# Two-layer transformer trunk with mixed token mixers and product-key expert lookup

A Trainium2 kernel in raw Bass, and a series of changes to it. Each change is traced through the code, then its result is given.

The kernel runs eight steps, two layers of four 128-token chunks, and keeps the whole activation `x` in SBUF. For each step a `front` of 30 stages normalises, projects through weight pieces in `wr`, runs dilated attention, stick-breaking attention, a gated unit and a short convolution, then picks 16 expert rows for each of eight heads. GpSimd gathers the chosen `u` and `v` rows into the slots of `ring`; VectorE takes dot products with the `u` rows, and TensorE sums the `v` rows into `psY` through diagonal weights made by ScalarE. The `front` of the next step is spread over the row loop of the current one on ScalarE, TensorE and VectorE. Named semaphores with counts worked out from the step, head and row order the engines, and `link` orders dependent instructions on one engine.

## The inputs

The reference program's inputs, by name, type and shape:

~~~text
x: float32 [1, 512, 1024]
g_mix_norm: float32 [2, 1024]
w_in: float32 [2, 1024, 2816]
w_sgu: float32 [2, 4, 128, 128]
b_sgu: float32 [2, 4, 128]
g_sgu_v: float32 [2, 256]
g_q_dil: float32 [2, 64]
g_k_dil: float32 [2, 64]
conv_w: float32 [2, 3, 256]
g_q_sb: float32 [2, 64]
g_k_sb: float32 [2, 64]
g_head_out: float32 [2, 1024]
w_out: float32 [2, 1024, 1024]
g_ffn_norm: float32 [2, 1024]
w_peer_q: float32 [2, 1024, 2048]
peer_sub_keys: float32 [2, 8, 2, 128, 128]
peer_u: float32 [2, 16384, 1024]
peer_v: float32 [2, 16384, 1024]
~~~

## The kernel

This version passes the check below.

~~~python
from contextlib import ExitStack
import numpy as np
import concourse.bass as bass
from concourse import mybir
F32 = mybir.dt.float32
U32 = mybir.dt.uint32
I32 = mybir.dt.int32
ALU = mybir.AluOpType
ACT = mybir.ActivationFunctionType
AX = mybir.AxisListType
P = 128
D = 1024
SEQ = 512
DEPTH = 2
NC = SEQ // P
STEPS = DEPTH * NC
KD = D // P
H, HD = 4, 64
MW = H * HD
PW = 256
N_IN, N_OUT, N_Q = 11, D // PW, 8
PIECES = N_IN + N_OUT + N_Q
PH, TOPK = 8, 16
SLOTS = PH * TOPK
HEADS = STEPS * PH
EPS = 1e-6
NEG = -1e30
LOWEST = -3.0e38
GELU_C = 2.0 * 0.7978845608028654
GELU_A = 0.044715
EXP_CAP = 80.0
IN_ORDER = [2, 3, 8, 9, 4, 10, 0, 1, 5, 6, 7]
DV, BV, SU, SV, CB = 4, 5, 6, 7, 8
NB = 12
NW = 3
ND = 4
BATCHES = 13
(ST_NORM1, ST_IN, ST_QK, ST_DIL, ST_SB, ST_SBPV, ST_SGU, ST_CONV, ST_CAT, ST_OUT, ST_NORM2, ST_TOPK, STAGES) = \
    (0, 1, 7, 8, 12, 16, 17, 18, 19, 20, 21, 22, 30)
SLOTS_PER_STAGE = 4
C_ID, C_TRI, C_ONE, C_BIAS = 0, P, 2 * P, 3 * P
C_MULT = C_BIAS + H * SEQ
C_STRICT = C_MULT + SEQ
C_NEG = C_STRICT + P
C_TRIL = C_NEG + P
C_IOTA = C_TRIL + P
C_EPS = C_IOTA + TOPK
C_WIDTH = C_EPS + 1
def constants():
    c = np.zeros((P, C_WIDTH), np.float32)
    row, col = np.arange(P)[:, None], np.arange(P)[None, :]
    c[:, C_ID:C_ID + P] = row == col
    c[:, C_TRI:C_TRI + P] = row >= col
    c[:, C_ONE:C_ONE + P] = 1.0
    delta = row + (NC - 1) * P - np.arange(SEQ)[None, :]
    mult = ((delta >= 0) & (delta <= 128)).astype(np.float32) + ((delta >= 0) & (delta % 4 == 0)) \
        + ((delta >= 0) & (delta % 16 == 0))
    for h in range(H):
        slope = np.float32(2.0 ** (-8.0 * (h + 1) / H))
        c[:, C_BIAS + h * SEQ:C_BIAS + (h + 1) * SEQ] = np.where(mult > 0, -slope * delta, NEG)
    c[:, C_MULT:C_MULT + SEQ] = mult
    c[:, C_STRICT:C_STRICT + P] = row < col
    c[:, C_NEG:C_NEG + P] = np.where(row < col, 0.0, NEG)
    c[:, C_TRIL:C_TRIL + P] = row <= col
    c[:, C_IOTA:C_IOTA + TOPK] = np.arange(TOPK)
    c[:, C_EPS] = EPS
    return c
def gather_plan():
    plan = []
    for J in range(HEADS + 1):
        for k in range(TOPK):
            if J < HEADS:
                plan.append(("u", J, k))
            if J >= 1:
                plan.append(("v", J - 1, k))
    return plan
def trunk(nc, x_in, cst_in, w_in, w_out, w_q, subkeys, w_sgu, b_sgu, conv_w, g_mix, g_head, g_ffn,
          g_sgu, g_qd, g_kd, g_qs, g_ks, *rest):
    tables_u, tables_v, out = rest[:DEPTH], rest[DEPTH:2 * DEPTH], rest[2 * DEPTH]
    plan = gather_plan()
    at = {g: q for q, g in enumerate(plan)}
    with ExitStack() as ctx:
        def sb(name, shape, dt=F32):
            return ctx.enter_context(nc.sbuf_tensor(name, shape, dt))
        def ps(name, shape):
            return ctx.enter_context(nc.psum_tensor(name, shape, F32))
        def sem(name):
            return ctx.enter_context(nc.semaphore(name))
        x = sb("x", [P, NC, D])
        ring = sb("ring", [P, NB, D])
        wr = sb("wr", [P, NW, KD, PW])
        cst = sb("cst", [P, C_WIDTH])
        gains = sb("gains", [P, 3, D])
        g64 = sb("g64", [P, 4, HD])
        gsv = sb("gsv", [P, MW])
        sgw = sb("sgw", [P, H, P])
        sgb = sb("sgb", [P, H])
        cvw = sb("cvw", [P, 2, 3])
        sub = sb("sub", [P, 2 * PH, P])
        hn = sb("hn", [P, D])
        hT = sb("hT", [P, KD, P])
        htok = sb("htok", [P, 2, D])
        tm = sb("tm", [P, 6, MW])
        fm = sb("fm", [P, 3, 2, P])
        vd = sb("vd", [P, NC, MW])
        vs = sb("vs", [P, NC, MW])
        kdT = sb("kdT", [P, 2, SEQ])
        ksT = sb("ksT", [P, 2, SEQ])
        qdT = sb("qdT", [P, 2, P])
        qsT = sb("qsT", [P, 2, P])
        sq = hn
        cat = sb("cat", [P, 4, MW])
        prob = sb("prob", [P, 2, SEQ])
        probT = sb("probT", [P, 2, SEQ])
        zs, soft = prob, probT
        later = sb("later", [P, SEQ])
        stick = sb("stick", [P, NC, SEQ])
        yc = sb("yc", [P, 2, P + 2])
        cv = sb("cv", [P, 2, P])
        ss = sb("ss", [P, 16])
        rs = sb("rs", [P, 16])
        nt = sb("nt", [P, 2, 16])
        nmax = sb("nmax", [P, H])
        den = sb("den", [P, H])
        rden = sb("rden", [P, H])
        qT = sb("qT", [P, 2, 2, P])
        sc = sb("sc", [P, 2, 2, P])
        sc2 = sb("sc2", [P, 2 * P])
        sv = sb("sv", [P, 2, TOPK])
        si = sb("si", [P, 2, TOPK], U32)
        sif = sb("sif", [P, 2, TOPK])
        cand = sb("cand", [P, TOPK, TOPK])
        top = sb("top", [P, TOPK])
        pos = sb("pos", [P, 3, TOPK], U32)
        posf = sb("posf", [P, 2, TOPK])
        hot = sb("hot", [P, TOPK, TOPK])
        pick = sb("pick", [P, 2, TOPK])
        idx = sb("idx", [P, 2, SLOTS], I32)
        gate = sb("gate", [P, 2, SLOTS])
        gsum = sb("gsum", [P, 2])
        adot = sb("adot", [P, SLOTS])
        gl = sb("gl", [P, TOPK])
        gle = sb("gle", [P, TOPK])
        wgt = sb("wgt", [P, 2, TOPK])
        diag = sb("diag", [P, ND, P])
        psY = ps("psY", [P, D])
        psP = ps("psP", [P, 2, 512])
        psT = ps("psT", [P, 2, 512])
        psS = ps("psS", [P, 512])
        psO = ps("psO", [P, 512])
        ident = cst[:, C_ID:C_ID + P]
        one = cst[:, C_ONE:C_ONE + 1]
        eps = cst[:, C_EPS:C_EPS + 1]
        s_cst = sem("s_cst")
        s_x = [sem(f"s_x{c}") for c in range(NC)]
        s_par = sem("params_loaded")
        w_landed = [sem(f"w_landed{i}") for i in range(NW)]
        g_landed = [sem(f"g_landed{i}") for i in range(NB)]
        piece_used = sem("piece_used")
        piece_ready = sem("piece_ready")
        psp_act = sem("psp_act")
        psp_dve = sem("psp_dve")
        tp_ready = sem("tp_ready")
        tp_taken = sem("tp_taken")
        sumsq = sem("sumsq")
        rough = sem("rough")
        normed = sem("normed")
        qk_done = sem("qk_done")
        scored = sem("scored")
        biased = sem("biased")
        expd = sem("expd")
        weighed = sem("weighed")
        dil_out = sem("dil_out")
        z_half = sem("z_half")
        z_ready = sem("z_ready")
        z_taken = sem("z_taken")
        softed = sem("softed")
        sum_ready = sem("sum_ready")
        lesser = sem("lesser")
        sticked = sem("sticked")
        sb_out = sem("sb_out")
        pso_free = sem("pso_free")
        gated = sem("gated")
        gelu_e = sem("gelu_e")
        sgu_in = sem("sgu_in")
        sgu_out = sem("sgu_out")
        conv_done = sem("conv_done")
        cat_sq = sem("cat_sq")
        x_mixed = sem("x_mixed")
        s_scores = sem("s_scores")
        s_taken = sem("s_taken")
        topped = sem("topped")
        top_exp = sem("top_exp")
        head_done = sem("head_done")
        dotted = sem("dotted")
        a_exp_in = sem("a_exp_in")
        a_exp = sem("a_exp")
        w_ready = sem("w_ready")
        diag_ready = sem("diag_ready")
        v_used = sem("v_used")
        x_done = sem("x_done")
        s_out = sem("s_out")
        dve_chain, act_chain = sem("dve_chain"), sem("act_chain")
        def uses_before(s):
            return sum(t % NC + 1 for t in range(s))
        def pso_use(s, n):
            return uses_before(s) + 3 * s + n
        def psp_freed(G):
            s, i = divmod(G, PIECES)
            d = N_OUT * s + min(max(i + 1 - N_IN, 0), N_OUT)
            if N_IN <= i < N_IN + N_OUT:
                return psp_dve, d
            return psp_act, (PIECES - N_OUT) * s + (i + 1 if i < N_IN else i + 1 - N_OUT)
        block = ctx.enter_context(nc.Block())
        @block.sync
        def _(sp):
            sp.dma_start(cst[:], cst_in).then_inc(s_cst, 16)
            for c in range(NC):
                sp.dma_start(x[:, c], x_in[c * P:(c + 1) * P]).then_inc(s_x[c], 16)
            for s in range(STEPS):
                l, c = divmod(s, NC)
                if c == 0:
                    if l:
                        sp.wait_ge(head_done, PH * s)
                    for i, g in enumerate((g_mix, g_head, g_ffn)):
                        sp.dma_start(gains[:, i], g[l].partition_broadcast(P)).then_inc(s_par, 16)
                    for i, g in enumerate((g_qd, g_kd, g_qs, g_ks)):
                        sp.dma_start(g64[:, i], g[l].partition_broadcast(P)).then_inc(s_par, 16)
                    sp.dma_start(gsv[:], g_sgu[l].partition_broadcast(P)).then_inc(s_par, 16)
                    for t, src in ((sgw, w_sgu), (sgb, b_sgu), (cvw, conv_w), (sub, subkeys)):
                        sp.dma_start(t[:], src[l]).then_inc(s_par, 16)
                for i in range(PIECES):
                    G = PIECES * s + i
                    if G >= NW:
                        sp.wait_ge(piece_used, G - NW + 1)
                    src = w_in[l, i] if i < N_IN else w_out[l, i - N_IN] if i < N_IN + N_OUT else w_q[l, i - N_IN - N_OUT]
                    sp.dma_start(wr[:, G % NW], src).then_inc(w_landed[G % NW], 16)
            for c in range(NC):
                sp.wait_ge(x_done, STEPS - NC + c + 1)
                sp.dma_start(out[c * P:(c + 1) * P], x[:, c]).then_inc(s_out, 16)
            sp.wait_ge(s_out, 16 * NC)
        N_PAR = 12 * 16
        @block.gpsimd
        def _(pool):
            for q, (kind, J, k) in enumerate(plan):
                s, h = divmod(J, PH)
                if kind == "u" and k == 0:
                    pool.wait_ge(head_done, J + 1)
                if q >= NB:
                    k0, J0, i0 = plan[q - NB]
                    pool.wait_ge(dotted if k0 == "u" else v_used, TOPK * J0 + i0 + 1)
                table = (tables_u if kind == "u" else tables_v)[s // NC]
                n = h * TOPK + k
                pool.indirect_dma_start(out=ring[:, q % NB], out_offset=None, in_=table,
                                        in_offset=bass.IndirectOffsetOnAxis(ap=idx[:, s % 2, n:n + 1], axis=0)
                                        ).then_inc(g_landed[q % NB], 16)
        def landed(eng, g):
            q = at[g]
            eng.wait_ge(g_landed[q % NB], 16 * (q // NB + 1))
        @block.scalar
        def _(act):
            made = [0]
            def link(ins):
                made[0] += 1
                ins.then_inc(act_chain, 1)
                act.wait_ge(act_chain, made[0])
            def rough_rsqrt(n, width, terms):
                act.wait_ge(sumsq, n)
                if n >= 2:
                    act.wait_ge(rough, n - 1)
                link(nc.scalar.activation(rs[:, :width], ss[:, :width], ACT.Ln, bias=eps, scale=1.0 / terms))
                nc.scalar.activation(rs[:, :width], rs[:, :width], ACT.Exp, scale=-0.5).then_inc(rough, 1)
            def take_batch(b, dst, width=512):
                act.wait_ge(tp_ready, b + 1)
                nc.scalar.activation(dst, psT[:, b % 2, :width], ACT.Copy).then_inc(tp_taken, 1)
            def row_sumsq(s):
                l, c = divmod(s, NC)
                link(nc.scalar.activation(sq[:], x[:, c], ACT.Square, accum_out=ss[:, 0:1]))
                act.sem_inc(sumsq, 1)
            def take_hT(b, count):
                if b:
                    act.wait_ge(piece_used, count)
                for i in range(2):
                    take_batch(b + i, hT[:, 4 * i:4 * i + 4].rearrange("p a b -> p (a b)"))
            def front(s, stage):
                l, c = divmod(s, NC)
                n = 5 * s
                B = BATCHES * s
                if stage in (ST_NORM1, ST_SGU, ST_NORM2):
                    b = B + {ST_NORM1: 0, ST_SGU: 4, ST_NORM2: 11}[stage]
                    if b:
                        act.wait_ge(tp_ready, b)
                if stage == ST_NORM1:
                    act.wait_ge(s_cst, 16)
                    act.wait_ge(s_x[c], 16)
                    if l:
                        act.wait_ge(x_done, s - NC + 1)
                    if s:
                        act.wait_ge(normed, 3 * s)
                    row_sumsq(s)
                    rough_rsqrt(n + 1, 1, D)
                    take_hT(B, PIECES * s)
                elif ST_IN <= stage < ST_QK:
                    for i in range(2 * (stage - ST_IN), min(2 * (stage - ST_IN) + 2, N_IN)):
                        G = PIECES * s + i
                        act.wait_ge(piece_ready, G + 1)
                        src = psP[:, G % 2, :PW]
                        if i == 0 and s:
                            act.wait_ge(cat_sq, s)
                        if i < 4:
                            dst = tm[:, i]
                        elif i in (DV, BV):
                            dst = (vd if i == DV else vs)[:, c]
                            if l:
                                act.wait_ge(sb_out, s)
                        elif i in (SU, SV):
                            dst = tm[:, 4 + i - SU]
                        else:
                            dst = fm[:, i - CB].rearrange("p a b -> p (a b)")
                        nc.scalar.activation(dst, src, ACT.Copy).then_inc(psp_act, 1)
                elif stage == ST_QK:
                    link(nc.scalar.activation(sq[:], tm[:, 0:4].rearrange("p a b -> p (a b)"), ACT.Square))
                    act.sem_inc(gated, 1)
                    rough_rsqrt(n + 2, 16, HD)
                    for i, (dq, dk) in enumerate(((qdT, kdT), (qsT, ksT))):
                        act.wait_ge(tp_ready, B + 2 + i + 1)
                        v = psT[:, (B + 2 + i) % 2].rearrange("p (a b) -> p a b", a=4)
                        nc.scalar.activation(dq[:], v[:, 0:2], ACT.Copy)
                        nc.scalar.activation(dk[:, :, c * P:(c + 1) * P], v[:, 2:4], ACT.Copy).then_inc(tp_taken, 1)
                elif ST_DIL <= stage < ST_SB:
                    h, w = stage - ST_DIL, (c + 1) * P
                    act.wait_ge(biased, H * s + h + 1)
                    nc.scalar.activation(prob[:, h % 2, :w], prob[:, h % 2, :w], ACT.Exp,
                                         bias=nmax[:, h:h + 1]).then_inc(expd, 1)
                    if h >= 2:
                        act.wait_ge(dil_out, H * s + h - 1)
                    take_batch(B + 4 + h, probT[:, h % 2, :w], w)
                elif ST_SB <= stage < ST_SBPV:
                    i = stage - ST_SB
                    if i > c:
                        return
                    u = uses_before(s) + i
                    act.wait_ge(z_ready, u + 1)
                    if i == 0:
                        act.wait_ge(dil_out, H * (s + 1))
                    if i >= 2:
                        act.wait_ge(sticked, u - 1)
                        act.wait_ge(lesser, u - 1)
                        act.wait_ge(sum_ready, u - 1)
                    link(nc.scalar.activation(soft[:, u % 2], psS[:], ACT.Abs))
                    nc.scalar.activation(zs[:, u % 2], psS[:], ACT.Copy)
                    link(nc.scalar.activation(soft[:, u % 2], soft[:, u % 2], ACT.Exp, scale=-1.0))
                    nc.scalar.activation(soft[:, u % 2], soft[:, u % 2], ACT.Ln, bias=one).then_inc(z_taken, 1)
                    act.wait_ge(lesser, u + 1)
                    if s:
                        act.wait_ge(sb_out, s)
                    nc.scalar.activation(stick[:, c - i], zs[:, u % 2], ACT.Exp).then_inc(sticked, 1)
                elif stage == ST_SGU:
                    act.wait_ge(gated, 3 * s + 2)
                    nc.scalar.activation(sq[:, :2 * MW], sq[:, :2 * MW], ACT.Exp).then_inc(gelu_e, 1)
                    act.wait_ge(gated, 3 * s + 3)
                    link(nc.scalar.activation(sq[:, :MW], tm[:, 5], ACT.Square))
                    act.sem_inc(gelu_e, 1)
                    rough_rsqrt(n + 3, 4, HD)
                elif stage == ST_CONV:
                    take_batch(B + 8, cat[:, 2], MW)
                elif stage == ST_CAT:
                    act.wait_ge(cat_sq, s + 1)
                    link(nc.scalar.activation(sq[:], cat[:].rearrange("p a b -> p (a b)"), ACT.Square))
                    act.sem_inc(gelu_e, 1)
                    rough_rsqrt(n + 4, 16, HD)
                elif stage == ST_OUT:
                    take_hT(B + 9, PIECES * s + N_IN)
                elif stage == ST_NORM2:
                    act.wait_ge(x_mixed, s + 1)
                    row_sumsq(s)
                    rough_rsqrt(n + 5, 1, D)
                    take_hT(B + 11, PIECES * s + N_IN + N_OUT)
                elif stage >= ST_TOPK:
                    h = stage - ST_TOPK
                    T = PH * s + h
                    G = PIECES * s + N_IN + N_OUT + h
                    act.wait_ge(piece_ready, G + 1)
                    if T >= 2:
                        act.wait_ge(s_scores, T - 1)
                        act.wait_ge(head_done, T - 1)
                    nc.scalar.activation(qT[:, T % 2].rearrange("p a b -> p (a b)"), psP[:, G % 2, :PW],
                                         ACT.Copy).then_inc(psp_act, 1)
                    act.wait_ge(s_scores, T + 1)
                    nc.scalar.activation(sc[:, T % 2].rearrange("p a b -> p (a b)"), psS[:, :2 * P],
                                         ACT.Copy).then_inc(s_taken, 1)
                    act.wait_ge(topped, T + 1)
                    nc.scalar.activation(gate[:, s % 2, h * TOPK:(h + 1) * TOPK], top[:], ACT.Exp,
                                         accum_out=gsum[:, 0:1]).then_inc(top_exp, 1)
            for stage in range(STAGES):
                front(0, stage)
            for J in range(HEADS + 1):
                for k in range(TOPK):
                    if J >= 1:
                        m = TOPK * (J - 1) + k
                        if k == 0:
                            act.wait_ge(w_ready, J)
                        if m >= ND:
                            act.wait_ge(v_used, m - ND + 1)
                        nc.scalar.activation(diag[:, m % ND], ident, ACT.Copy,
                                             scale=wgt[:, (J - 1) % 2, k:k + 1]).then_inc(diag_ready, 1)
                    slot = J % PH * TOPK + k
                    if J + PH < HEADS and slot % SLOTS_PER_STAGE == 0 and slot // SLOTS_PER_STAGE < STAGES:
                        front(J // PH + 1, slot // SLOTS_PER_STAGE)
                if J < HEADS:
                    act.wait_ge(a_exp_in, J + 1)
                    nc.scalar.activation(gle[:], gle[:], ACT.Exp).then_inc(a_exp, 1)
        @block.tensor
        def _(pe):
            def transposes(b, srcs):
                if b >= 2:
                    pe.wait_ge(tp_taken, b - 1)
                for i, src in enumerate(srcs):
                    last = nc.tensor.transpose(psT[:, b % 2, i * P:(i + 1) * P], src, ident)
                last.then_inc(tp_ready, 1)
            def project(s, i):
                G = PIECES * s + i
                pe.wait_ge(w_landed[G % NW], 16 * (G // NW + 1))
                if G >= 2:
                    pe.wait_ge(*psp_freed(G - 2))
                w = wr[:, G % NW]
                if CB <= i < N_IN or i >= N_IN + N_OUT:
                    for b in range(2):
                        for k in range(KD):
                            last = nc.tensor.matmul(psP[:, G % 2, b * P:(b + 1) * P], w[:, k, b * P:(b + 1) * P],
                                                    hT[:, k], start=(k == 0), stop=(k == KD - 1))
                else:
                    for k in range(KD):
                        last = nc.tensor.matmul(psP[:, G % 2, :PW], hT[:, k], w[:, k], start=(k == 0), stop=(k == KD - 1))
                last.then_inc(piece_ready, 1)
                pe.wait_ge(piece_ready, G + 1)
                pe.sem_inc(piece_used, 1)
            def score(s, h):
                l, c = divmod(s, NC)
                if h == 0:
                    pe.wait_ge(tp_taken, BATCHES * s + 4)
                    if s:
                        pe.wait_ge(s_taken, PH * s)
                else:
                    pe.wait_ge(biased, H * s + h)
                r = slice(HD * (h % 2), HD * (h % 2) + HD)
                nc.tensor.matmul(psS[:, :(c + 1) * P], qdT[r, h // 2], kdT[r, h // 2, :(c + 1) * P],
                                 start=True, stop=True).then_inc(scored, 1)
            def logits(s, i):
                l, c = divmod(s, NC)
                u = uses_before(s) + i
                if i == 0:
                    pe.wait_ge(biased, H * (s + 1))
                else:
                    pe.wait_ge(z_taken, u)
                kc = c - i
                for h in (0, 2, 1, 3):
                    if h == 1:
                        last.then_inc(z_half, 1)
                        pe.wait_ge(z_half, u + 1)
                    r = slice(HD * (h % 2), HD * (h % 2) + HD)
                    last = nc.tensor.matmul(psS[:, h * P:(h + 1) * P], ksT[r, h // 2, kc * P:(kc + 1) * P],
                                            qsT[r, h // 2], start=True, stop=True)
                last.then_inc(z_ready, 1)
            def pso_wait(s, n):
                if pso_use(s, n):
                    pe.wait_ge(pso_free, pso_use(s, n))
            def front(s, stage):
                l, c = divmod(s, NC)
                B = BATCHES * s
                if stage in (ST_NORM1, ST_OUT, ST_NORM2):
                    n, b = {ST_NORM1: (1, 0), ST_OUT: (2, 9), ST_NORM2: (3, 11)}[stage]
                    pe.wait_ge(normed, 3 * s + n)
                    for i in range(2):
                        transposes(B + b + i, [hn[:, (4 * i + j) * P:(4 * i + j + 1) * P] for j in range(4)])
                    pe.wait_ge(tp_taken, B + b + 2)
                    if stage == ST_OUT:
                        for i in range(N_OUT):
                            project(s, N_IN + i)
                elif ST_IN <= stage < ST_QK:
                    for i in range(2 * (stage - ST_IN), min(2 * (stage - ST_IN) + 2, N_IN)):
                        project(s, i)
                elif stage == ST_QK:
                    pe.wait_ge(qk_done, s + 1)
                    for i in range(2):
                        transposes(B + 2 + i, [hn[:, (4 * i + j) * P:(4 * i + j + 1) * P] for j in range(4)])
                elif ST_DIL <= stage < ST_SB:
                    h = stage - ST_DIL
                    if h == 0:
                        score(s, 0)
                    if h + 1 < H:
                        score(s, h + 1)
                    pe.wait_ge(weighed, H * s + h + 1)
                    transposes(B + 4 + h, [prob[:, h % 2, j * P:(j + 1) * P] for j in range(c + 1)])
                    pe.wait_ge(tp_taken, B + 4 + h + 1)
                    if h == 0:
                        pso_wait(s, 0)
                    for j in range(c + 1):
                        last = nc.tensor.matmul(psO[:, h * HD:(h + 1) * HD], probT[:, h % 2, j * P:(j + 1) * P],
                                                vd[:, j, h * HD:(h + 1) * HD], start=(j == 0), stop=(j == c))
                    last.then_inc(dil_out, 1)
                elif ST_SB <= stage < ST_SBPV:
                    i = stage - ST_SB
                    if i > c:
                        return
                    u = uses_before(s) + i
                    if i == 0:
                        logits(s, 0)
                    if i < c:
                        logits(s, i + 1)
                    pe.wait_ge(softed, u + 1)
                    pso_wait(s, 1 + i)
                    last = nc.tensor.matmul(psO[:], cst[:, C_TRI:C_TRI + P], soft[:, u % 2], start=True, stop=(i == 0))
                    if i:
                        last = nc.tensor.matmul(psO[:], cst[:, C_ONE:C_ONE + P], later[:], start=False, stop=True)
                    last.then_inc(sum_ready, 1)
                elif stage == ST_SBPV:
                    pe.wait_ge(sticked, uses_before(s + 1))
                    pso_wait(s, c + 2)
                    for h in range(H):
                        for j in range(c + 1):
                            last = nc.tensor.matmul(psO[:, h * HD:(h + 1) * HD], stick[:, j, h * P:(h + 1) * P],
                                                    vs[:, j, h * HD:(h + 1) * HD], start=(j == 0), stop=(j == c))
                    last.then_inc(sb_out, 1)
                elif stage == ST_SGU:
                    pe.wait_ge(sgu_in, s + 1)
                    pso_wait(s, c + 3)
                    for h in range(H):
                        last = nc.tensor.matmul(psO[:, h * HD:(h + 1) * HD], sgw[:, h], tm[:, 5, h * HD:(h + 1) * HD],
                                                start=True, stop=True)
                    last.then_inc(sgu_out, 1)
                elif stage == ST_CONV:
                    pe.wait_ge(conv_done, s + 1)
                    transposes(B + 8, [cv[:, 0], cv[:, 1]])
                elif stage >= ST_TOPK:
                    h = stage - ST_TOPK
                    T = PH * s + h
                    project(s, N_IN + N_OUT + h)
                    pe.wait_ge(*psp_freed(PIECES * s + N_IN + N_OUT + h))
                    if h == 0:
                        pe.wait_ge(z_taken, uses_before(s + 1))
                    else:
                        pe.wait_ge(s_taken, T)
                    for b in range(2):
                        last = nc.tensor.matmul(psS[:, b * P:(b + 1) * P], qT[:, T % 2, b], sub[:, 2 * h + b],
                                                start=True, stop=True)
                    last.then_inc(s_scores, 1)
            pe.wait_ge(s_cst, 16)
            pe.wait_ge(s_par, N_PAR)
            for stage in range(STAGES):
                front(0, stage)
            for J in range(HEADS + 1):
                for k in range(TOPK):
                    if J >= 1:
                        s, h = divmod(J - 1, PH)
                        n = h * TOPK + k
                        landed(pe, ("v", J - 1, k))
                        pe.wait_ge(diag_ready, TOPK * (J - 1) + k + 1)
                        if n == 0 and s:
                            pe.wait_ge(x_done, s)
                        r = ring[:, at[("v", J - 1, k)] % NB]
                        for b in range(2):
                            last = nc.tensor.matmul(psY[:, b * 512:(b + 1) * 512], diag[:, (TOPK * (J - 1) + k) % ND],
                                                    r[:, b * 512:(b + 1) * 512], start=(n == 0), stop=(n == SLOTS - 1))
                        last.then_inc(v_used, 1)
                    slot = J % PH * TOPK + k
                    if J + PH < HEADS and slot % SLOTS_PER_STAGE == 0 and slot // SLOTS_PER_STAGE < STAGES:
                        if slot == 0 and (J // PH + 1) % NC == 0:
                            pe.wait_ge(s_par, N_PAR * ((J // PH + 1) // NC + 1))
                        front(J // PH + 1, slot // SLOTS_PER_STAGE)
        @block.vector
        def _(dve):
            v = nc.vector
            made = [0]
            def link(ins):
                made[0] += 1
                ins.then_inc(dve_chain, 1)
                dve.wait_ge(dve_chain, made[0])
            def sharpen(n, width, terms):
                m, r, t, u = ss[:, :width], rs[:, :width], nt[:, 0, :width], nt[:, 1, :width]
                link(v.tensor_scalar(t, m, 1.0 / terms, EPS, ALU.mult, ALU.add))
                dve.wait_ge(rough, n)
                link(v.tensor_tensor(u, r, r, ALU.mult))
                link(v.tensor_tensor(u, u, t, ALU.mult))
                link(v.tensor_scalar(u, u, -0.5, 1.5, ALU.mult, ALU.add))
                link(v.tensor_tensor(r, r, u, ALU.mult))
            def gelu_exponent(dst, tmp, src):
                link(v.tensor_tensor(tmp, src, src, ALU.mult))
                link(v.tensor_scalar(tmp, tmp, -GELU_C * GELU_A, -GELU_C, ALU.mult, ALU.add))
                link(v.tensor_tensor(tmp, tmp, src, ALU.mult))
            def per_head(t, heads):
                return t[:, :heads].unsqueeze(2).broadcast_to([P, heads, HD])
            def top16(src, values, places, width):
                link(v.max(values[:, 0:8], src))
                link(v.max_index(places[:, 0:8], values[:, 0:8], src))
                link(v.match_replace(sc2[:, :width], values[:, 0:8], src, LOWEST))
                link(v.max(values[:, 8:16], sc2[:, :width]))
                link(v.max_index(places[:, 8:16], values[:, 8:16], sc2[:, :width]))
            def front(s, stage):
                l, c = divmod(s, NC)
                n = 5 * s
                if stage == ST_NORM1:
                    if s:
                        dve.wait_ge(tp_ready, BATCHES * s)
                    dve.wait_ge(sumsq, n + 1)
                    sharpen(n + 1, 1, D)
                    v.scalar_tensor_tensor(out=hn[:], in0=x[:, c], scalar=rs[:, 0:1], in1=gains[:, 0],
                                           op0=ALU.mult, op1=ALU.mult).then_inc(normed, 1)
                elif stage == ST_QK:
                    dve.wait_ge(gated, 3 * s + 1)
                    v.tensor_reduce(ss[:], sq[:].rearrange("p (h d) -> p h d", d=HD), AX.X, ALU.add).then_inc(sumsq, 1)
                    dve.wait_ge(sumsq, n + 2)
                    sharpen(n + 2, 16, HD)
                    dve.wait_ge(tp_ready, BATCHES * s + 2)
                    hv = hn[:].rearrange("p (h d) -> p h d", d=HD)
                    link(v.tensor_tensor(hv, tm[:, 0:4].rearrange("p a (h d) -> p (a h) d", d=HD), per_head(rs, 16), ALU.mult))
                    h4 = hn[:].rearrange("p (a h d) -> p a h d", a=4, d=HD)
                    link(v.tensor_tensor(h4, h4, g64[:].unsqueeze(2).broadcast_to([P, 4, H, HD]), ALU.mult))
                    q = hn[:].rearrange("p (a b c) -> p a b c", a=2, b=2)[:, :, 0]
                    v.tensor_scalar(q, q, HD ** -0.5, None, ALU.mult).then_inc(qk_done, 1)
                elif ST_DIL <= stage < ST_SB:
                    h, w = stage - ST_DIL, (c + 1) * P
                    N = H * s + h
                    pr = prob[:, h % 2, :w]
                    o = C_BIAS + h * SEQ + (NC - 1 - c) * P
                    if h == 0 and s:
                        dve.wait_ge(sb_out, s)
                    if h >= 2:
                        dve.wait_ge(tp_ready, BATCHES * s + 4 + h - 1)
                    dve.wait_ge(scored, N + 1)
                    link(v.tensor_tensor(pr, psS[:, :w], cst[:, o:o + w], ALU.add))
                    v.tensor_reduce(nmax[:, h:h + 1], pr, AX.X, ALU.max, negate=True).then_inc(biased, 1)
                    dve.wait_ge(expd, N + 1)
                    o = C_MULT + (NC - 1 - c) * P
                    v.tensor_tensor_reduce(out=pr, in0=pr, in1=cst[:, o:o + w], scale=1.0, scalar=0.0, op0=ALU.mult,
                                           op1=ALU.add, accum_out=den[:, h:h + 1]).then_inc(weighed, 1)
                    if h == H - 1:
                        dve.wait_ge(weighed, N + 1)
                        link(v.reciprocal(rden[:], den[:]))
                        dve.wait_ge(dil_out, N + 1)
                        if s:
                            dve.wait_ge(gelu_e, 3 * s)
                        v.tensor_tensor(cat[:, 1].rearrange("p (h d) -> p h d", d=HD),
                                        psO[:, :MW].rearrange("p (h d) -> p h d", d=HD), per_head(rden, H),
                                        ALU.mult).then_inc(pso_free, 1)
                elif ST_SB <= stage < ST_SBPV:
                    i = stage - ST_SB
                    if i > c:
                        return
                    u = uses_before(s) + i
                    z, f = zs[:, u % 2], soft[:, u % 2]
                    dve.wait_ge(z_taken, u + 1)
                    if i == 1:
                        link(v.tensor_copy(later[:], soft[:, (u - 1) % 2]))
                    elif i > 1:
                        dve.wait_ge(sum_ready, u)
                        link(v.tensor_tensor(later[:], later[:], soft[:, (u - 1) % 2], ALU.add))
                    def masked(t):
                        return t.rearrange("p (h q) -> p h q", q=P)
                    def mask(o):
                        return cst[:, o:o + P].unsqueeze(1).broadcast_to([P, H, P])
                    ins = v.scalar_tensor_tensor(out=f, in0=z, scalar=0.0, in1=f, op0=ALU.max, op1=ALU.add)
                    if i == 0:
                        link(ins)
                        ins = v.tensor_tensor(masked(f), masked(f), mask(C_STRICT), ALU.mult)
                    ins.then_inc(softed, 1)
                    dve.wait_ge(sum_ready, u + 1)
                    link(v.tensor_tensor(z, z, psO[:], ALU.subtract))
                    if i == 0:
                        link(v.tensor_scalar(z, z, 0.0, None, ALU.min))
                        v.tensor_tensor(masked(z), masked(z), mask(C_NEG), ALU.add).then_inc(lesser, 1)
                    else:
                        v.tensor_scalar(z, z, 0.0, None, ALU.min).then_inc(lesser, 1)
                    dve.wait_ge(lesser, u + 1)
                    dve.sem_inc(pso_free, 1)
                elif stage == ST_SBPV:
                    dve.wait_ge(sb_out, s + 1)
                    v.tensor_copy(cat[:, 3], psO[:, :MW]).then_inc(pso_free, 1)
                elif stage == ST_SGU:
                    uv = tm[:, 4:6].rearrange("p a b -> p (a b)")
                    e = sq[:, :2 * MW]
                    dve.wait_ge(qk_done, s + 1)
                    gelu_exponent(None, e, uv)
                    v.tensor_scalar(e, e, EXP_CAP, None, ALU.min).then_inc(gated, 1)
                    dve.wait_ge(gelu_e, 3 * s + 1)
                    link(v.tensor_scalar(e, e, 1.0, None, ALU.add))
                    link(v.reciprocal(e, e))
                    v.tensor_tensor(uv, uv, e, ALU.mult).then_inc(gated, 1)
                    if c == 0:
                        link(v.tensor_tensor(sgw[:], sgw[:], cst[:, C_TRIL:C_TRIL + P].unsqueeze(1).broadcast_to([P, H, P]), ALU.mult))
                    dve.wait_ge(gelu_e, 3 * s + 2)
                    v.tensor_reduce(ss[:, :H], sq[:, :MW].rearrange("p (h d) -> p h d", d=HD), AX.X, ALU.add).then_inc(sumsq, 1)
                    dve.wait_ge(sumsq, n + 3)
                    sharpen(n + 3, H, HD)
                    vv = tm[:, 5].rearrange("p (h d) -> p h d", d=HD)
                    link(v.tensor_tensor(vv, vv, per_head(rs, H), ALU.mult))
                    v.tensor_tensor(tm[:, 5], tm[:, 5], gsv[:], ALU.mult).then_inc(sgu_in, 1)
                    dve.wait_ge(sgu_out, s + 1)
                    for h in range(H):
                        o = slice(h * HD, (h + 1) * HD)
                        last = v.scalar_tensor_tensor(out=cat[:, 0, o], in0=psO[:, o], scalar=sgb[:, h:h + 1],
                                                      in1=tm[:, 4, o], op0=ALU.add, op1=ALU.mult)
                    last.then_inc(pso_free, 1)
                elif stage == ST_CONV:
                    if c == 0:
                        link(v.memset(yc[:, :, 0:2], 0.0))
                    else:
                        link(v.tensor_copy(yc[:, :, 0:2], yc[:, :, P:P + 2]))
                    link(v.tensor_tensor(yc[:, :, 2:], fm[:, 1], fm[:, 2], ALU.mult))
                    if s:
                        dve.wait_ge(tp_ready, BATCHES * (s - 1) + 9)
                    for b in range(2):
                        link(v.tensor_scalar(cv[:, b], yc[:, b, 0:P], cvw[:, b, 0:1], None, ALU.mult))
                        for t in (1, 2):
                            link(v.scalar_tensor_tensor(out=cv[:, b], in0=yc[:, b, t:t + P], scalar=cvw[:, b, t:t + 1],
                                                        in1=cv[:, b], op0=ALU.mult, op1=ALU.add))
                    v.tensor_tensor(cv[:], cv[:], fm[:, 0], ALU.mult).then_inc(conv_done, 1)
                elif stage == ST_CAT:
                    dve.wait_ge(tp_taken, BATCHES * s + 9)
                    dve.wait_ge(pso_free, pso_use(s + 1, 0))
                    dve.sem_inc(cat_sq, 1)
                    dve.wait_ge(gelu_e, 3 * s + 3)
                    v.tensor_reduce(ss[:], sq[:].rearrange("p (h d) -> p h d", d=HD), AX.X, ALU.add).then_inc(sumsq, 1)
                    dve.wait_ge(sumsq, n + 4)
                    sharpen(n + 4, 16, HD)
                    dve.wait_ge(tp_ready, BATCHES * s + 4)
                    hv = hn[:].rearrange("p (h d) -> p h d", d=HD)
                    link(v.tensor_tensor(hv, cat[:].rearrange("p a (h d) -> p (a h) d", d=HD), per_head(rs, 16), ALU.mult))
                    v.tensor_tensor(hn[:], hn[:], gains[:, 1], ALU.mult).then_inc(normed, 1)
                elif stage == ST_OUT:
                    for i in range(N_OUT):
                        G = PIECES * s + N_IN + i
                        dve.wait_ge(piece_ready, G + 1)
                        xs = x[:, c, i * PW:(i + 1) * PW]
                        v.tensor_tensor(xs, xs, psP[:, G % 2, :PW], ALU.add).then_inc(psp_dve, 1)
                    dve.wait_ge(psp_dve, N_OUT * (s + 1))
                    dve.sem_inc(x_mixed, 1)
                elif stage == ST_NORM2:
                    dve.wait_ge(sumsq, n + 5)
                    sharpen(n + 5, 1, D)
                    if s >= 2:
                        dve.wait_ge(dotted, SLOTS * (s - 1))
                    link(v.scalar_tensor_tensor(out=htok[:, s % 2], in0=x[:, c], scalar=rs[:, 0:1], in1=gains[:, 2],
                                                op0=ALU.mult, op1=ALU.mult))
                    dve.wait_ge(tp_ready, BATCHES * s + 11)
                    v.tensor_copy(hn[:], htok[:, s % 2]).then_inc(normed, 1)
                elif stage >= ST_TOPK:
                    h = stage - ST_TOPK
                    T = PH * s + h
                    if h == 0 and s >= 2:
                        dve.wait_ge(v_used, SLOTS * (s - 1))
                    dve.wait_ge(s_taken, T + 1)
                    for b in range(2):
                        top16(sc[:, T % 2, b], sv[:, b], si[:, b], P)
                    link(v.tensor_tensor(cand[:], sv[:, 0].unsqueeze(2).broadcast_to([P, TOPK, TOPK]),
                                         sv[:, 1].unsqueeze(1).broadcast_to([P, TOPK, TOPK]), ALU.add))
                    if T:
                        dve.wait_ge(top_exp, T)
                    top16(cand[:].rearrange("p a b -> p (a b)"), top, pos[:, 0], TOPK * TOPK)
                    link(v.tensor_scalar(gsum[:, 1:2], top[:, 0:1], 1.0, None, ALU.mult))
                    v.tensor_scalar(top[:], top[:], gsum[:, 1:2], None, ALU.subtract).then_inc(topped, 1)
                    link(v.tensor_copy(sif[:], si[:]))
                    link(v.tensor_scalar(pos[:, 1], pos[:, 0], 4, None, ALU.logical_shift_right))
                    link(v.tensor_scalar(pos[:, 2], pos[:, 0], 15, None, ALU.bitwise_and))
                    link(v.tensor_copy(posf[:], pos[:, 1:3]))
                    for b in range(2):
                        link(v.tensor_tensor(hot[:], posf[:, b].unsqueeze(2).broadcast_to([P, TOPK, TOPK]),
                                             cst[:, C_IOTA:C_IOTA + TOPK].unsqueeze(1).broadcast_to([P, TOPK, TOPK]), ALU.is_equal))
                        link(v.tensor_tensor(hot[:], hot[:], sif[:, b].unsqueeze(1).broadcast_to([P, TOPK, TOPK]), ALU.mult))
                        link(v.tensor_reduce(pick[:, b], hot[:], AX.X, ALU.add))
                    o = slice(h * TOPK, (h + 1) * TOPK)
                    link(v.scalar_tensor_tensor(out=idx[:, s % 2, o], in0=pick[:, 0], scalar=float(P), in1=pick[:, 1],
                                                op0=ALU.mult, op1=ALU.add))
                    dve.wait_ge(top_exp, T + 1)
                    link(v.reciprocal(gsum[:, 1:2], gsum[:, 0:1]))
                    g = gate[:, s % 2, o]
                    v.tensor_scalar(g, g, gsum[:, 1:2], None, ALU.mult).then_inc(head_done, 1)
            def add_peer(s):
                dve.wait_ge(v_used, SLOTS * (s + 1))
                v.tensor_tensor(x[:, s % NC], x[:, s % NC], psY[:], ALU.add).then_inc(x_done, 1)
            dve.wait_ge(s_cst, 16)
            dve.wait_ge(s_par, N_PAR)
            for stage in range(STAGES):
                front(0, stage)
            for J in range(HEADS + 1):
                s, h = divmod(J, PH)
                for k in range(TOPK):
                    if J < HEADS:
                        n = h * TOPK + k
                        landed(dve, ("u", J, k))
                        if n == 0:
                            dve.wait_ge(head_done, J + 1)
                        r = ring[:, at[("u", J, k)] % NB]
                        v.tensor_tensor_reduce(out=r, in0=r, in1=htok[:, s % 2], scale=1.0, scalar=0.0,
                                               op0=ALU.mult, op1=ALU.add, accum_out=adot[:, n:n + 1]).then_inc(dotted, 1)
                    slot = h * TOPK + k
                    if J + PH < HEADS and slot % SLOTS_PER_STAGE == 0 and slot // SLOTS_PER_STAGE < STAGES:
                        if slot == 0 and (s + 1) % NC == 0:
                            dve.wait_ge(s_par, N_PAR * ((s + 1) // NC + 1))
                        front(s + 1, slot // SLOTS_PER_STAGE)
                if J < HEADS:
                    a = adot[:, h * TOPK:(h + 1) * TOPK]
                    dve.wait_ge(dotted, TOPK * (J + 1))
                    gelu_exponent(None, gl[:], a)
                    v.tensor_scalar(gle[:], gl[:], EXP_CAP, None, ALU.min).then_inc(a_exp_in, 1)
                    dve.wait_ge(a_exp, J + 1)
                    link(v.tensor_scalar(gl[:], gle[:], 1.0, None, ALU.add))
                    link(v.reciprocal(gl[:], gl[:]))
                    link(v.tensor_tensor(gl[:], gl[:], a, ALU.mult))
                    if J >= 2:
                        dve.wait_ge(diag_ready, TOPK * (J - 1))
                    v.tensor_tensor(wgt[:, J % 2], gl[:], gate[:, s % 2, h * TOPK:(h + 1) * TOPK], ALU.mult).then_inc(w_ready, 1)
                if J >= PH and J % PH == 0:
                    add_peer(J // PH - 1)
def kernel(x, g_mix_norm, w_in, w_sgu, b_sgu, g_sgu_v, g_q_dil, g_k_dil, conv_w, g_q_sb, g_k_sb, g_head_out,
           w_out, g_ffn_norm, w_peer_q, peer_sub_keys, peer_u, peer_v):
    import concourse.bacc as bacc
    from concourse.bass_utils import run_bass_kernel_spmd
    def pieces(w):
        w = np.asarray(w)
        return w.reshape(DEPTH, KD, P, -1, PW).transpose(0, 3, 2, 1, 4)
    ins = {
        "x": np.asarray(x).reshape(SEQ, D),
        "cst": constants(),
        "w_in": pieces(w_in)[:, IN_ORDER],
        "w_out": pieces(w_out),
        "w_q": pieces(w_peer_q),
        "subkeys": np.asarray(peer_sub_keys).reshape(DEPTH, 2 * PH, P, P).transpose(0, 3, 1, 2),
        "w_sgu": np.asarray(w_sgu).transpose(0, 3, 1, 2),
        "b_sgu": np.asarray(b_sgu).transpose(0, 2, 1),
        "conv_w": np.asarray(conv_w).reshape(DEPTH, 3, 2, P).transpose(0, 3, 2, 1),
        "g_mix": np.asarray(g_mix_norm), "g_head": np.asarray(g_head_out), "g_ffn": np.asarray(g_ffn_norm),
        "g_sgu": np.asarray(g_sgu_v), "g_qd": np.asarray(g_q_dil), "g_kd": np.asarray(g_k_dil),
        "g_qs": np.asarray(g_q_sb), "g_ks": np.asarray(g_k_sb),
        "u0": np.asarray(peer_u)[0], "u1": np.asarray(peer_u)[1],
        "v0": np.asarray(peer_v)[0], "v1": np.asarray(peer_v)[1],
    }
    nc = bacc.Bacc("TRN2", target_bir_lowering=False, num_devices=1)
    arrays, args = {}, []
    for name, a in ins.items():
        a = np.ascontiguousarray(a)
        arrays["in_" + name] = a
        args.append(nc.dram_tensor("in_" + name, a.shape, mybir.dt.from_np(a.dtype), kind="ExternalInput").ap())
    args.append(nc.dram_tensor("out", (SEQ, D), F32, kind="ExternalOutput").ap())
    trunk(nc, *args)
    r = run_bass_kernel_spmd(nc, [arrays], core_ids=[0])
    return r.results[0]["out"].reshape(1, SEQ, D)
~~~

## The check

Each version is built for the chip and then run in the instruction-level simulator with its race detector on. The run must end, and the outputs must be finite and agree with the reference within bounds. A version can fail by a data race (a PSUM bank conflict among them), a semaphore race, a deadlock, NaN or inf, wrong values, a read of memory that it has not written, or a refusal by the build. The simulator fills memory that was never written with NaN and refuses most reads of bytes that still belong to an earlier tile.

## Change 1, to the kernel above

This one passes the check and is taken as given; a later change starts from it.

~~~diff
--- before.py
+++ after.py
@@ -368,13 +368,13 @@
                     act.wait_ge(cat_sq, s + 1)
                     link(nc.scalar.activation(sq[:], cat[:].rearrange("p a b -> p (a b)"), ACT.Square))
                     act.sem_inc(gelu_e, 1)
-                    rough_rsqrt(n + 4, 16, HD)
+                    rough_rsqrt(5 * s + 4, 16, HD)
                 elif stage == ST_OUT:
                     take_hT(B + 9, PIECES * s + N_IN)
                 elif stage == ST_NORM2:
                     act.wait_ge(x_mixed, s + 1)
                     row_sumsq(s)
-                    rough_rsqrt(n + 5, 1, D)
+                    rough_rsqrt(5 * s + 5, 1, D)
                     take_hT(B + 11, PIECES * s + N_IN + N_OUT)
                 elif stage >= ST_TOPK:
                     h = stage - ST_TOPK
~~~

## Change 2, to the kernel above

~~~diff
--- before.py
+++ after.py
@@ -22,6 +22,8 @@
 PIECES = N_IN + N_OUT + N_Q
 PH, TOPK = 8, 16
 SLOTS = PH * TOPK
+PE_K = [k for k in range(TOPK) if k % 4 != 3]
+DVE_K = [k for k in range(TOPK) if k % 4 == 3]
 HEADS = STEPS * PH
 EPS = 1e-6
 NEG = -1e30
@@ -198,6 +200,7 @@
         w_ready = sem("w_ready")
         diag_ready = sem("diag_ready")
         v_used = sem("v_used")
+        vx_used = sem("vx_used")
         x_done = sem("x_done")
         s_out = sem("s_out")
         dve_chain, act_chain = sem("dve_chain"), sem("act_chain")
@@ -248,7 +251,12 @@
                     pool.wait_ge(head_done, J + 1)
                 if q >= NB:
                     k0, J0, i0 = plan[q - NB]
-                    pool.wait_ge(dotted if k0 == "u" else v_used, TOPK * J0 + i0 + 1)
+                    if k0 == "u":
+                        pool.wait_ge(dotted, TOPK * J0 + i0 + 1)
+                    elif i0 in DVE_K:
+                        pool.wait_ge(vx_used, len(DVE_K) * J0 + DVE_K.index(i0) + 1)
+                    else:
+                        pool.wait_ge(v_used, len(PE_K) * J0 + PE_K.index(i0) + 1)
                 table = (tables_u if kind == "u" else tables_v)[s // NC]
                 n = h * TOPK + k
                 pool.indirect_dma_start(out=ring[:, q % NB], out_offset=None, in_=table,
@@ -396,8 +404,8 @@
                 front(0, stage)
             for J in range(HEADS + 1):
                 for k in range(TOPK):
-                    if J >= 1:
-                        m = TOPK * (J - 1) + k
+                    if J >= 1 and k in PE_K:
+                        m = len(PE_K) * (J - 1) + PE_K.index(k)
                         if k == 0:
                             act.wait_ge(w_ready, J)
                         if m >= ND:
@@ -551,17 +559,18 @@
                 front(0, stage)
             for J in range(HEADS + 1):
                 for k in range(TOPK):
-                    if J >= 1:
+                    if J >= 1 and k in PE_K:
                         s, h = divmod(J - 1, PH)
                         n = h * TOPK + k
+                        m = len(PE_K) * (J - 1) + PE_K.index(k)
                         landed(pe, ("v", J - 1, k))
-                        pe.wait_ge(diag_ready, TOPK * (J - 1) + k + 1)
+                        pe.wait_ge(diag_ready, m + 1)
                         if n == 0 and s:
                             pe.wait_ge(x_done, s)
                         r = ring[:, at[("v", J - 1, k)] % NB]
                         for b in range(2):
-                            last = nc.tensor.matmul(psY[:, b * 512:(b + 1) * 512], diag[:, (TOPK * (J - 1) + k) % ND],
-                                                    r[:, b * 512:(b + 1) * 512], start=(n == 0), stop=(n == SLOTS - 1))
+                            last = nc.tensor.matmul(psY[:, b * 512:(b + 1) * 512], diag[:, m % ND],
+                                                    r[:, b * 512:(b + 1) * 512], start=(n == 0), stop=(h == PH - 1 and k == PE_K[-1]))
                         last.then_inc(v_used, 1)
                     slot = J % PH * TOPK + k
                     if J + PH < HEADS and slot % SLOTS_PER_STAGE == 0 and slot // SLOTS_PER_STAGE < STAGES:
@@ -748,7 +757,8 @@
                     h = stage - ST_TOPK
                     T = PH * s + h
                     if h == 0 and s >= 2:
-                        dve.wait_ge(v_used, SLOTS * (s - 1))
+                        dve.wait_ge(v_used, len(PE_K) * PH * (s - 1))
+                        dve.wait_ge(vx_used, len(DVE_K) * PH * (s - 1))
                     dve.wait_ge(s_taken, T + 1)
                     for b in range(2):
                         top16(sc[:, T % 2, b], sv[:, b], si[:, b], P)
@@ -776,7 +786,8 @@
                     g = gate[:, s % 2, o]
                     v.tensor_scalar(g, g, gsum[:, 1:2], None, ALU.mult).then_inc(head_done, 1)
             def add_peer(s):
-                dve.wait_ge(v_used, SLOTS * (s + 1))
+                dve.wait_ge(v_used, len(PE_K) * PH * (s + 1))
+                dve.wait_ge(vx_used, len(DVE_K) * PH * (s + 1))
                 v.tensor_tensor(x[:, s % NC], x[:, s % NC], psY[:], ALU.add).then_inc(x_done, 1)
             dve.wait_ge(s_cst, 16)
             dve.wait_ge(s_par, N_PAR)
@@ -793,6 +804,16 @@
                         r = ring[:, at[("u", J, k)] % NB]
                         v.tensor_tensor_reduce(out=r, in0=r, in1=htok[:, s % 2], scale=1.0, scalar=0.0,
                                                op0=ALU.mult, op1=ALU.add, accum_out=adot[:, n:n + 1]).then_inc(dotted, 1)
+                    if J >= 1 and k in DVE_K:
+                        m = len(DVE_K) * (J - 1) + DVE_K.index(k)
+                        xs = x[:, (J - 1) // PH % NC]
+                        landed(dve, ("v", J - 1, k))
+                        dve.wait_ge(w_ready, J)
+                        if m:
+                            dve.wait_ge(vx_used, m)
+                        v.scalar_tensor_tensor(out=xs, in0=ring[:, at[("v", J - 1, k)] % NB],
+                                               scalar=wgt[:, (J - 1) % 2, k:k + 1], in1=xs,
+                                               op0=ALU.mult, op1=ALU.add).then_inc(vx_used, 1)
                     slot = h * TOPK + k
                     if J + PH < HEADS and slot % SLOTS_PER_STAGE == 0 and slot // SLOTS_PER_STAGE < STAGES:
                         if slot == 0 and (s + 1) % NC == 0:
@@ -808,7 +829,7 @@
                     link(v.reciprocal(gl[:], gl[:]))
                     link(v.tensor_tensor(gl[:], gl[:], a, ALU.mult))
                     if J >= 2:
-                        dve.wait_ge(diag_ready, TOPK * (J - 1))
+                        dve.wait_ge(diag_ready, len(PE_K) * (J - 1))
                     v.tensor_tensor(wgt[:, J % 2], gl[:], gate[:, s % 2, h * TOPK:(h + 1) * TOPK], ALU.mult).then_inc(w_ready, 1)
                 if J >= PH and J % PH == 0:
                     add_peer(J // PH - 1)
~~~

The change moves every fourth `v` row from TensorE's `psY` accumulation to a VectorE multiply-add into `x`, counted by the new semaphore `vx_used`. Two things are to be checked: whether each `ring`, `diag` and `wgt` reuse waits on the count of the engine that reads it, and whether the accumulations into `x` are ordered against each other, `add_peer` and every other access of that slice.

`PE_K` has 12 rows of a head and `DVE_K` has 4. For a `ring` slot whose `v` row VectorE reads, `pool` waits on `vx_used` at 4 per head; for TensorE's, on `v_used` at 12 per head. `diag` has 4 slots, and row `m` waits for `v_used` at `m - 3`, which row `m - 4` raises. VectorE rewrites `wgt[:, J % 2]` after `diag_ready` reaches `12 * (J - 1)`, every copy of head `J - 2`. Its own reads of that head ended when, in loop `J` at `k = 3`, `vx_used` reached `4 * (J - 1)`. Each reuse follows its reader.

Multiply-add `m` waits for `vx_used` at `m`, so it starts from its predecessor's finished result. `front(s)` ends before loop `8 * s + 1` brings the first one, and ScalarE's square of the slice was acknowledged through `sumsq`. `add_peer` waits for 96 and 32 rows per step, exactly eight heads of 12 and 4. The next layer's `ST_NORM1` and the output DMA wait on `x_done`, raised after it. Every access of the slice is ordered.

Verdict: it passes the check.

Result: the version passed the check.

## Change 3, on top of change 1

~~~diff
--- before.py
+++ after.py
@@ -284,7 +284,7 @@
                     take_batch(b + i, hT[:, 4 * i:4 * i + 4].rearrange("p a b -> p (a b)"))
             def front(s, stage):
                 l, c = divmod(s, NC)
-                n = 5 * s
+                n = 4 * s
                 B = BATCHES * s
                 if stage in (ST_NORM1, ST_SGU, ST_NORM2):
                     b = B + {ST_NORM1: 0, ST_SGU: 4, ST_NORM2: 11}[stage]
@@ -361,7 +361,7 @@
                     act.wait_ge(gated, 3 * s + 3)
                     link(nc.scalar.activation(sq[:, :MW], tm[:, 5], ACT.Square))
                     act.sem_inc(gelu_e, 1)
-                    rough_rsqrt(n + 3, 4, HD)
+                    rough_rsqrt(5 * s + 3, 4, HD)
                 elif stage == ST_CONV:
                     take_batch(B + 8, cat[:, 2], MW)
                 elif stage == ST_CAT:
~~~

In ScalarE's `front`, the change sets `n` to `4 * s` and writes the `ST_SGU` count as `5 * s + 3`, leaving `n` in use at `ST_NORM1` and `ST_QK`. Two things are to be checked: whether the `sumsq` wait at `ST_QK` holds `Ln` until VectorE's reduction for that step has filled `ss`, and whether the `ST_NORM1` waits on `sumsq` and `rough` still order `ss` and `rs`.

Each step raises `sumsq` five times, in `ST_NORM1`, `ST_QK`, `ST_SGU`, `ST_CAT` and `ST_NORM2`. Step 0 leaves it at 5, and `row_sumsq` in `ST_NORM1` of step 1 makes it 6. At `ST_QK` of step 1, `rough_rsqrt(n + 2, 16, HD)` now gets 4 + 2 = 6, while VectorE's `v.tensor_reduce(ss[:], ...)` is the increment to 7. ScalarE squares `tm` into `sq`, raises `gated` to 4, which releases that reduction, and goes on. `act.wait_ge(sumsq, n)` with 6 is met already, and `rough` reached the awaited 5 in step 0. `Ln` can read the 16 columns of `ss` before or while VectorE writes them.

At `ST_NORM1` of step 1 the awaited counts fall to 5 and 4. There the `ss` column is ScalarE's own accumulator output, and `link` waits on `act_chain` for it. `rs` is guarded by `act.wait_ge(normed, 3 * s)`, which follows VectorE's use of it in step 0. That place holds; the read of `ss` at `ST_QK` is a data race.

Verdict: it fails with a data race.

Result: the version failed with a data race.

~~~text
RaceCondition: Single-core race (core 0)
READ(ss) without proper synchronization with prior op WRITE(ss) which is DVE instruction #408, but this READ is only synchronized with DVE instructions through #387.
Prior Instruction I-21727 : DVE TensorReduce wait:S[gated]>=4 out=[dt.float32@ss_set:[[16, 128], [1, 16]]] in=[dt.float32@hn_set:[[1024, 128], [64, 16], [1, 64]]] op=AluOpType.add axis=AxisListType.X  update:S[sumsq]++1
Current Instruction I-8954 : ACT Activation wait:S[rough]>=5 out=[dt.float32@rs_set:[[16, 128], [1, 16]]] in=[dt.float32@ss_set:[[16, 128], [1, 16]], dt.float32@cst_set+3344:[[3345, 128], [1, 1]], 0.015625, 0] func=ActivationFunctionType.Ln  update:S[act_chain]++1
~~~

## Change 4, to the kernel above

~~~diff
--- before.py
+++ after.py
@@ -332,7 +332,7 @@
                     act.wait_ge(biased, H * s + h + 1)
                     nc.scalar.activation(prob[:, h % 2, :w], prob[:, h % 2, :w], ACT.Exp,
                                          bias=nmax[:, h:h + 1]).then_inc(expd, 1)
-                    if h >= 2:
+                    if H * s + h >= 2:
                         act.wait_ge(dil_out, H * s + h - 1)
                     take_batch(B + 4 + h, probT[:, h % 2, :w], w)
                 elif ST_SB <= stage < ST_SBPV:
~~~

On ScalarE, the change makes the `dil_out` wait before the `probT` copy depend on `H * s + h` instead of `h`, so later steps also wait at their first two heads. Two things are to be checked: whether the `dil_out` count awaited at those heads is reached without work behind ScalarE's wait, and whether every earlier reader of `probT`, including through `soft`, finishes before `take_batch` overwrites it.

TensorE raises `dil_out` once per head, so heads 2 and 3 of step `s - 1` bring it to `4 * s - 1` and `4 * s`. Heads 0 and 1 of step `s` now await exactly these. In step `s - 1`, at `ST_SB` with `i == 0`, ScalarE has already passed `act.wait_ge(dil_out, H * (s + 1))`, which is `4 * s` there. Both added waits are met on arrival and depend on nothing behind them.

Heads 2 and 3 keep their count, `4 * s + h - 1`, which head `h - 2` raises after reading the same half of `probT`. In step 0, heads 0 and 1 are the first writers of the two halves. In later steps the waits cover the `ST_DIL` readers, and the other readers come through `soft`. In the final pass of step `s - 1` ScalarE waits for `lesser` at `u + 1`. VectorE raises it after its linked reads of `soft` into `later` and after `dve.wait_ge(sum_ready, u + 1)`, raised by the pass's last `psO` matmul, which is or follows the one that reads `soft[:, u % 2]`. Matmuls complete in program order, so earlier passes are over too, and `take_batch` overwrites only finished data.

Verdict: it passes the check.

Result: the version passed the check.

## Change 5, to the kernel above

~~~diff
--- before.py
+++ after.py
@@ -31,7 +31,7 @@
 EXP_CAP = 80.0
 IN_ORDER = [2, 3, 8, 9, 4, 10, 0, 1, 5, 6, 7]
 DV, BV, SU, SV, CB = 4, 5, 6, 7, 8
-NB = 12
+NB = 16
 NW = 3
 ND = 4
 BATCHES = 13
@@ -108,7 +108,7 @@
         ksT = sb("ksT", [P, 2, SEQ])
         qdT = sb("qdT", [P, 2, P])
         qsT = sb("qsT", [P, 2, P])
-        sq = hn
+        sq = sb("sq", [P, D])
         cat = sb("cat", [P, 4, MW])
         prob = sb("prob", [P, 2, SEQ])
         probT = sb("probT", [P, 2, SEQ])
~~~

The change raises `NB` from 12 to 16, lengthening `ring` and `g_landed`, and gives `sq` its own SBUF tensor instead of naming `hn`. Two things are to be checked: whether all SBUF tensors together, with both additions, fit in the bytes a partition offers the allocator, and whether no stage passes data between `sq` and `hn` through their shared storage.

`ring` is `[P, NB, D]` in 4-byte words, so 16 slots take 65,536 bytes per partition, and the separate `sq` takes 4,096. The Trainium skill's page "SBUF — State Buffer" gives 224 KiB per partition less 16 KiB of descriptor scratch, which is 212,992 bytes. In the order of the `sb` calls, `x` to `gains` take 16,384 + 65,536 + 24,576 + 13,380 + 12,288 = 132,164. `g64` to `sub` add 12,328, `hn` to `qsT` add 44,032, and `sq` to `later` add 18,432, making 206,956. That leaves at most 6,036 bytes, and `stick`, `[P, NC, SEQ]`, needs 8,192.

On the second place, ScalarE's `Square` fills `sq` at `ST_QK` and `ST_CAT` for VectorE's reductions, and at `ST_SGU` the view `e` of `sq` is written before it is read. VectorE writes `hn` in `ST_NORM1`, `ST_QK`, `ST_CAT` and `ST_NORM2` before the transposes read it. Each read is of data written under its own name, so splitting them loses nothing. The allocation of `stick` is what cannot be met.

Verdict: the build refuses it.

Result: the version was refused by the build.

~~~text
AssertionError: ran out of SBUF while allocating tensor stick (dt.float32[128, 4, 512]); need 8192B, have 5824B (base=223520, top=229344)
  line 845, in kernel: trunk(nc, *args)
  line 117, in trunk: stick = sb("stick", [P, NC, SEQ])
  line 84, in sb: return ctx.enter_context(nc.sbuf_tensor(name, shape, dt))
~~~

## Change 6, to the kernel above

~~~diff
--- before.py
+++ after.py
@@ -31,7 +31,7 @@
 EXP_CAP = 80.0
 IN_ORDER = [2, 3, 8, 9, 4, 10, 0, 1, 5, 6, 7]
 DV, BV, SU, SV, CB = 4, 5, 6, 7, 8
-NB = 12
+NB = 16
 NW = 3
 ND = 4
 BATCHES = 13
~~~

The change raises `NB` from 12 to 16, which lengthens `ring` and adds four `g_landed` semaphores. Two things are to be checked: whether the SBUF tensors, with the longer `ring`, fit in the bytes a partition offers the allocator, and whether the gathers, now allowed to run further ahead, still wait for the last reader of each slot and for valid `idx` entries.

`ring` is `[P, NB, D]` in 4-byte words, so it grows from 49,152 to 65,536 bytes per partition. A partition has 224 KiB, and 16 KiB of it is descriptor scratch, leaving 212,992 bytes. In the order of the `sb` calls, `x` to `gains` take 16,384 + 65,536 + 24,576 + 13,380 + 12,288 = 132,164. `g64` to `sub` add 12,328 and `hn` to `qsT` add 44,032, with `sq` only a name for `hn`. `cat`, `prob`, `probT`, `later`, `stick` and `yc` add 23,568, making 212,092. That leaves at most 900 bytes, and `cv`, `[P, 2, P]`, needs 1,024.

The gathers themselves scale with `NB`. `pool` looks up `plan[q - NB]` and waits on `dotted` or `v_used` at that entry's own count, so each slot still waits for its last reader. `pool.wait_ge(head_done, J + 1)` holds them until `idx` is written, and VectorE rewrites a half of `idx` only after `v_used` reaches `SLOTS * (s - 1)`. That place holds, but the build cannot place `cv`.

Verdict: the build refuses it.

Result: the version was refused by the build.

~~~text
AssertionError: ran out of SBUF while allocating tensor cv (dt.float32[128, 2, 128]); need 1024B, have 688B (base=228656, top=229344)
  line 845, in kernel: trunk(nc, *args)
  line 119, in trunk: cv = sb("cv", [P, 2, P])
  line 84, in sb: return ctx.enter_context(nc.sbuf_tensor(name, shape, dt))
~~~

## Change 7, to the kernel above

~~~diff
--- before.py
+++ after.py
@@ -108,7 +108,7 @@
         ksT = sb("ksT", [P, 2, SEQ])
         qdT = sb("qdT", [P, 2, P])
         qsT = sb("qsT", [P, 2, P])
-        sq = hn
+        sq = sb("sq", [P, D])
         cat = sb("cat", [P, 4, MW])
         prob = sb("prob", [P, 2, SEQ])
         probT = sb("probT", [P, 2, SEQ])
~~~

The change gives `sq` its own `[P, D]` SBUF tensor where it was another name for `hn`. Two things are to be checked: whether all SBUF tensors together, with these 4096 bytes added, fit in what a partition offers the allocator, and whether every read of `sq` or `hn` finds data written under that same name, ordered by the existing semaphores.

`sq` as `[P, D]` in 4-byte words adds 4,096 bytes per partition. The Trainium skill's page "SBUF — State Buffer" gives 224 KiB less 16 KiB of descriptor scratch, which is 212,992 bytes. In the order of the `sb` calls, `x` to `gains` take 16,384 + 49,152 + 24,576 + 13,380 + 12,288 = 115,780. `g64` to `sub` add 12,328, `hn` to `qsT` add 44,032, and `sq` to `later` add 18,432. `stick`, `yc` and `cv` add 10,256, and the small tensors from `ss` to `wgt` add 11,192, making 212,020. That leaves at most 972 bytes, and the last tensor, `diag`, `[P, ND, P]`, needs 2,048.

On the second place, `sq` is filled by ScalarE's `Square` or by `gelu_exponent` and read under that name, ordered by `gated` and `gelu_e`. `hn` is written by VectorE and read by the transposes, ordered by `normed` and `qk_done`. No read takes data left under the other name, so that place holds. The build stops at the allocation of `diag`.

Verdict: the build refuses it.

Result: the version was refused by the build.

~~~text
AssertionError: ran out of SBUF while allocating tensor diag (dt.float32[128, 4, 128]); need 2048B, have 672B (base=228672, top=229344)
  line 845, in kernel: trunk(nc, *args)
  line 145, in trunk: diag = sb("diag", [P, ND, P])
  line 84, in sb: return ctx.enter_context(nc.sbuf_tensor(name, shape, dt))
~~~
